# A change to a kernel

A Trainium2 kernel in raw Bass. Each change is traced through the code before it is run; then its result is given, and at the end why.

## The inputs

From the reference program:

~~~python
D_MODEL = 1024
BATCH = 1
SEQ = 256
DEPTH = 1
N_HEADS_A = 8
HEAD_DIM = 64
WIDTH_A = N_HEADS_A * HEAD_DIM
IDX_HEADS = 8
IDX_DIM = 64
TOPK_MAX = 256
N_HEADS_B = 8
WIDTH_B = N_HEADS_B * HEAD_DIM
N_BUCKETS = 32
MAX_DISTANCE = 128
PEER_HEADS = 8
N_KEYS = 128
N_EXPERTS = N_KEYS * N_KEYS
PEER_QDIM = 256
PEER_HALF = PEER_QDIM // 2
PEER_TOPK = 16
Q_BLOCK = 128
TOK_CHUNK = 128
EPS = 1e-6
IN_SPLIT_SIZES = (WIDTH_A, WIDTH_A, WIDTH_A,
                  IDX_HEADS * IDX_DIM, IDX_DIM, IDX_HEADS,
                  WIDTH_B, WIDTH_B, WIDTH_B,
                  D_MODEL, D_MODEL)
IN_WIDTH = 3 * WIDTH_A + IDX_HEADS * IDX_DIM + IDX_DIM + IDX_HEADS + 3 * WIDTH_B + 2 * D_MODEL
N_META = 16
NORM_EPS = 1e-6
SSM_WIDTH = D_MODEL // 2
SSM_GROUP = 16
SSM_GROUPS = SSM_WIDTH // SSM_GROUP
SSM_STATE = 64
ML_WIDTH = D_MODEL
ML_HEADS = 4
ML_HEAD_DIM = ML_WIDTH // ML_HEADS
ML_CHUNK = 64
ML_CONV = 4
ML_QKV_BLOCK = 4
PEER_NKEYS = 128
PEER_HALF_2 = PEER_QDIM // 2
def setup_inputs(seed=0):
    out = dict(first_inputs(seed))
    for name, value in second_inputs(seed + 1).items():
        if name != "x":
            out[name + "_2"] = value
    return out
def setup_inputs(seed=0):
    import zlib
    import numpy as np
    out = dict(_drawn_inputs(seed))
    spreads = {}
    factors = {'b_ada': 3.443,
     'norm1_g': 2.896,
     'norm2_g': 2.737,
     'ssm_a_re_2': 64.0,
     'ssm_a_im_2': 39.536,
     'ssm_log_dt_2': 43.128,
     'ssm_b_re_2': 52.456,
     'ssm_b_im_2': 51.352,
     'ssm_c_re_2': 52.552,
     'ssm_c_im_2': 50.632,
     'ssm_w_glu_2': 11.217,
     'ssm_b_glu_2': 191.916,
     'ml_conv_b_2': 3.104,
     'ml_norm_g_2': 4.787,
     'norm2_g_2': 5.036,
     'final_norm_g_2': 21.984,
     'ml_skip_2': 3.291}
    for name, (base, spread) in spreads.items():
        noise = np.random.default_rng([zlib.crc32(name.encode()), seed]).standard_normal(out[name].shape)
        drawn = base * np.exp(spread * noise) if base else spread * noise
        out[name] = __import__('jax').numpy.asarray(drawn.astype(out[name].dtype))
    for name, factor in factors.items():
        out[name] = (out[name] * factor).astype(out[name].dtype)
    return out
~~~

## The kernel

This version passes the check below. Parts that the changes do not touch are left out, as marked.

~~~python
import math
from contextlib import ExitStack
import numpy as np
import concourse.bass as bass
from concourse import mybir
F32 = mybir.dt.float32
I32 = mybir.dt.int32
U32 = mybir.dt.uint32
ALU = mybir.AluOpType
ACT = mybir.ActivationFunctionType
AX = mybir.AxisListType
P = 128
D = 1024
KD = D // P
TOK = 256
TT = TOK // P
META = 16
TALL = TOK + META
HEADS = 8
# ... lines 20 to 23 left out
BUCKETS = 32
PH = 8
PK = 16
NKEYS = 128
EPS = 1e-6
S5G, S5C, S5N = 32, 16, 64
MH, MDH = 4, 256
HALVES = 8
CHUNK = 2048
BANKS = 8
# ... lines 34 to 39 stand in the diff
NEG = -1.0e38
TAKEN = -3.0e38
BIG = 1.0e30
GRID = []
_at = 0
for _a, _b, _w in ((0, 1, 16), (1, 2, 8), (2, 4, 5), (4, 8, 3), (8, 16, 1)):
    GRID.append((_a, _b, _w, _at))
    _at += (_b - _a) * _w
# ... lines 48 to 54 stand in the diff
    _at += _c
NVEC = _at
DENSE_AT = {}
NDENSE = 0
LOADS = []
PHASE = {}
# ... lines 61 to 67 stand in the diff
        if chunks:
            DENSE_AT[name] = NDENSE
            for c in range(chunks):
                LOADS.append(("dense", NDENSE + c, unit, 2))
                unit += 2
            NDENSE += chunks
            continue
        order = [("u", e) for e in range(AHEAD)]
        for e in range(NKEYS):
# ... lines 77 to 83 left out
for _n, _l in enumerate(LOADS):
    ARRIVED.append(16 * sum(1 for _m in LOADS[:_n + 1] if _m[2] % HALVES == _l[2] % HALVES))
FREED_BY = []
# ... lines 87 to 92 left out
class Signal:
    def __init__(self, sem):
        self.sem, self.base = sem, CREDIT
    def at(self, n):
        return n + self.base
    def advance(self, n):
        self.base += n
class Chain:
    def __init__(self, eng, steps):
        self.eng, self.steps = eng, steps
# ... lines 103 to 105 left out
    def wait(self):
        self.eng.wait_ge(self.steps.sem, self.steps.base)
    def then(self, ins):
        self(ins)
        self.wait()
class K:
    pass
def load(k, sp, n):
    what, at, unit, size = LOADS[n]
# ... lines 115 to 121 left out
    sp.dma_start(dst, src).then_inc(k.w_loaded[slot], 16)
def refill(k, sp, n, used, counts):
    for c in range(n):
        gone = k.at + c
        for m in range(k.loaded, NLOADS):
            if FREED_BY[m] > gone:
                break
            sig, count = counts[c] if used is None else (used, counts[c])
            sp.wait_ge(sig.sem, sig.at(count))
            load(k, sp, m)
            k.loaded = m + 1
def arrived(k, eng, c):
    n = k.at + c
    slot = LOADS[n][2] % HALVES
    eng.wait_ge(k.w_loaded[slot], ARRIVED[n])
def chunk(k, c):
# ... lines 138 to 144 stand in the diff
    emptied = {"act": k.act_emptied, "dve": k.dve_emptied}
    def mine(j):
        return who if who != "alt" else ("act", "dve")[j % 2]
    with nc.Block() as block:
        @block.sync
        def _(sp):
            refill(k, sp, nchunks, k.tile_ready, [(c + 1) * tpc for c in range(nchunks)])
        @block.tensor
        def _(pe):
            for j in range(ntiles):
# ... lines 155 to 158 left out
                before, ahead = (j // 2, BANKS // 2) if who == "alt" else (j, BANKS)
                pe.wait_ge(emptied[mine(j)].sem, emptied[mine(j)].at(before - ahead + 1))
                out = k.bank[j % BANKS][:, 0:cols]
                n0 = (j % tpc) * P
                for kk in range(nk):
                    ins = nc.tensor.matmul(out, w[:, kk, n0:n0 + P], rhs(kk), start=kk == 0, stop=kk == nk - 1)
                ins.then_inc(k.tile_ready.sem, 1)
        def emptying(eng, name):
            for j in range(ntiles):
# ... lines 168 to 173 stand in the diff
                emptying(act, "act")
        if who != "act":
# ... lines 176 to 181 stand in the diff
        k.act_emptied.advance(ntiles // 2)
        k.dve_emptied.advance(ntiles // 2)
    else:
        emptied[who].advance(ntiles)
def copy_to(k, dst):
    def evac(name, i, ps):
        out = dst[:, bass.ds(i, 1), :].rearrange("p a n -> p (a n)")
        if name == "act":
            return k.nc.scalar.activation(out, ps, ACT.Copy)
        return k.nc.vector.tensor_copy(out, ps)
    return evac
def rmsnorm_t(k, src, cols, dst, gain, shift):
    nc = k.nc
    with ExitStack() as ctx:
        sq = ctx.enter_context(nc.sbuf_tensor(k.name("sq"), [P, KD, TALL], F32))
        rs = ctx.enter_context(nc.sbuf_tensor(k.name("rs"), [P, 2, TALL], F32))
        with nc.Block() as block:
            @block.vector
            def _(dve):
                ch = Chain(dve, k.dve_step)
                nc.vector.tensor_tensor(sq[:, :, 0:cols], src, src, ALU.mult).then_inc(k.sq_ready.sem, 1)
                dve.wait_ge(k.tile_ready.sem, k.tile_ready.at(1))
                ch.then(nc.vector.tensor_scalar(rs[:, 0, 0:cols], k.bank[0][:, 0:cols], 1.0 / D, EPS, ALU.mult, ALU.add))
                nc.vector.reciprocal(rs[:, 1, 0:cols], rs[:, 0, 0:cols]).then_inc(k.recip_ready.sem, 1)
                dve.wait_ge(k.act_emptied.sem, k.act_emptied.at(1))
                nc.vector.tensor_tensor(sq[:, :, 0:cols], src, rs[:, 0:1, 0:cols].broadcast_to([P, KD, cols]),
                                        ALU.mult).then_inc(k.sq_ready.sem, 1)
            @block.tensor
            def _(pe):
                pe.wait_ge(k.sq_ready.sem, k.sq_ready.at(1))
                for kk in range(KD):
                    ins = nc.tensor.matmul(k.bank[0][:, 0:cols], k.ones[:, :], sq[:, kk, 0:cols],
                                           start=kk == 0, stop=kk == KD - 1)
                ins.then_inc(k.tile_ready.sem, 1)
            @block.scalar
            def _(act):
                act.wait_ge(k.recip_ready.sem, k.recip_ready.at(1))
                nc.scalar.activation(rs[:, 0, 0:cols], rs[:, 1, 0:cols], ACT.Sqrt).then_inc(k.act_emptied.sem, 1)
                act.wait_ge(k.sq_ready.sem, k.sq_ready.at(2))
                for kk in range(KD):
                    nc.scalar.activation(dst[:, kk, :], sq[:, kk, 0:cols], ACT.Identity,
                                         scale=gain[:, kk:kk + 1],
                                         bias=0.0 if shift is None else shift[:, kk:kk + 1])
    k.sq_ready.advance(2)
# ... lines 226 to 269 stand in the diff
            refill(k, sp, 5, k.tile_ready, [2, 4, 6, 8, 10])
        @block.tensor
        def _(pe):
            for c in range(4):
                arrived(k, pe, c)
                w = chunk(k, c).rearrange("p (k n) -> p k n", k=KD)
                for tt in range(TT):
                    for kk in range(KD):
                        ins = nc.tensor.matmul(k.bank[2 * c + tt][:, 0:256], k.h[:, kk, tt * P:(tt + 1) * P], w[:, kk, :],
# ... lines 279 to 282 left out
            pe.wait_ge(k.act_emptied.sem, k.act_emptied.at(1))
# ... lines 284 to 294 left out
        def _(act):
            for c in range(4):
                act.wait_ge(k.tile_ready.sem, k.tile_ready.at(2 * c + 1))
                nc.scalar.activation(v[:, 0, c * 256:(c + 1) * 256], k.bank[2 * c][:, 0:256], ACT.Copy)\
                    .then_inc(k.act_emptied.sem, 1)
            act.wait_ge(k.tile_ready.sem, k.tile_ready.at(9))
            nc.scalar.activation(kit[:, :], k.bank[0][:, 0:TOK], ACT.Copy)
        @block.vector
        def _(dve):
            for c in range(4):
                dve.wait_ge(k.tile_ready.sem, k.tile_ready.at(2 * c + 2))
                nc.vector.tensor_copy(v[:, 1, c * 256:(c + 1) * 256], k.bank[2 * c + 1][:, 0:256])\
                    .then_inc(k.dve_emptied.sem, 1)
            dve.wait_ge(k.tile_ready.sem, k.tile_ready.at(10))
            nc.vector.tensor_scalar(wi[:, :], k.bank[1][:, 0:16], IDX_SCALE, None, ALU.mult)
# ... lines 310 to 313 left out
def position_bias(k, bias):
    nc = k.nc
    width = 3 * P
    with ExitStack() as ctx:
        row = ctx.enter_context(nc.sbuf_tensor("bias_row", [P, HEADS, width], F32))
        rel = ctx.enter_context(nc.sbuf_tensor("rel_spread", [BUCKETS, HEADS, P], F32))
        with nc.Block() as block:
            @block.tensor
            def _(pe):
                pe.wait_ge(k.dve_emptied.sem, k.dve_emptied.at(1))
                for h in range(HEADS):
                    nc.tensor.matmul(k.bank[h][:, 0:width], rel[:, h, :], k.onehot[:, :],
                                     start=True, stop=True).then_inc(k.tile_ready.sem, 1)
            @block.vector
            def _(dve):
                nc.vector.tensor_copy(rel[:, :, :], k.rel[:, :].unsqueeze(2).broadcast_to([BUCKETS, HEADS, P]))\
                    .then_inc(k.dve_emptied.sem, 1)
                for h in range(HEADS):
                    dve.wait_ge(k.tile_ready.sem, k.tile_ready.at(h + 1))
                    nc.vector.tensor_copy(row[:, h, :], k.bank[h][:, 0:width]).then_inc(k.dve_emptied.sem, 1)
            @block.gpsimd
            def _(pool):
                pool.wait_ge(k.dve_emptied.sem, k.dve_emptied.at(HEADS + 1))
                pool.dma_start(k.bias_dram, row[:, :, :]).then_inc(k.bias_dma, 16)
                pool.wait_ge(k.bias_dma, 16)
                src = bass.AP(k.bias_dram.tensor, P - 1, [[HEADS * width - 1, P], [width, HEADS], [1, 2 * P]])
                pool.dma_start(bias[:, :, :], src).then_inc(k.bias_dma, 16)
                pool.wait_ge(k.bias_dma, 32)
    k.tile_ready.advance(HEADS)
    k.dve_emptied.advance(HEADS + 1)
def index_selection(k, pt, kit, wi, bias0, bias1):
    nc = k.nc
    with ExitStack() as ctx:
        relu = ctx.enter_context(nc.sbuf_tensor("relu", [P, 4, TOK], F32))
        score = ctx.enter_context(nc.sbuf_tensor("score", [P, TT, TOK], F32))
        top = ctx.enter_context(nc.sbuf_tensor("top", [P, TT, 8], F32))
        mask = ctx.enter_context(nc.sbuf_tensor("negmask", [P, P], F32))
        items = [(tt, h) for tt in range(TT) for h in range(HEADS)]
        with nc.Block() as block:
            @block.tensor
            def _(pe):
                for n, (tt, h) in enumerate(items):
                    s, r = P * (tt + 1), slice(64 * (h % 2), 64 * (h % 2) + 64)
                    pe.wait_ge(k.act_emptied.sem, k.act_emptied.at(n - 3))
                    nc.tensor.matmul(k.bank[n % 4][:, 0:s], pt[r, 8 + h // 2, tt * P:(tt + 1) * P], kit[r, 0:s],
                                     start=True, stop=True).then_inc(k.tile_ready.sem, 1)
            @block.scalar
            def _(act):
                for n, (tt, h) in enumerate(items):
                    s = P * (tt + 1)
                    act.wait_ge(k.tile_ready.sem, k.tile_ready.at(n + 1))
                    act.wait_ge(k.dve_emptied.sem, k.dve_emptied.at(n - 3))
                    nc.scalar.activation(relu[:, n % 4, 0:s], k.bank[n % 4][:, 0:s], ACT.Relu)\
                        .then_inc(k.act_emptied.sem, 1)
            @block.vector
            def _(dve):
                ch = Chain(dve, k.dve_step)
                ch.then(nc.vector.tensor_scalar(mask[:, :], k.const[:, C_LOW], -NEG, NEG, ALU.mult, ALU.add))
                for n, (tt, h) in enumerate(items):
                    s = P * (tt + 1)
                    dve.wait_ge(k.act_emptied.sem, k.act_emptied.at(n + 1))
# ... lines 375 to 407 left out
def attentions(k, pt, v, bias0, bias1, yt):
# ... lines 409 to 412 left out
    with ExitStack() as ctx:
# ... lines 414 to 423 left out
        with nc.Block() as block:
            @block.tensor
            def _(pe):
                def scores(n):
                    kind, tt, h = items[n]
                    s, r = P * (tt + 1), slice(64 * (h % 2), 64 * (h % 2) + 64)
                    q, kk = (0, 4) if kind == 0 else (12, 16)
                    pe.wait_ge(prob.sem, prob.at(n - 1))
                    nc.tensor.matmul(k.bank[n % 2][:, 0:s], pt[r, q + h // 2, tt * P:(tt + 1) * P],
                                     pt[r, kk + h // 2, 0:s], start=True, stop=True).then_inc(qk.sem, 1)
                def values(n):
                    kind, tt, h = items[n]
                    pe.wait_ge(k.act_emptied.sem, k.act_emptied.at(n + 1))
# ... lines 437 to 444 left out
                for n, (kind, tt, h) in enumerate(items):
# ... lines 446 to 448 left out
                    pe.wait_ge(k.act_emptied.sem, k.act_emptied.at(n - 1))
# ... lines 450 to 452 left out
                    ins.then_inc(k.trans_ready.sem, 1)
# ... lines 454 to 457 left out
            def _(act):
                def copy(n):
                    kind, tt, h = items[n]
                    act.wait_ge(k.trans_ready.sem, k.trans_ready.at(n + 1))
                    act.wait_ge(k.tile_ready.sem, k.tile_ready.at(n - 1))
                    nc.scalar.activation(prt[:, n % 2, 0:tt + 1, :].rearrange("p a b -> p (a b)"),
                                         k.bank[2 + n % 2][:, 0:(tt + 1) * P], ACT.Copy)\
                        .then_inc(k.act_emptied.sem, 1)
                for n, (kind, tt, h) in enumerate(items):
                    s, b = P * (tt + 1), n % 2
                    beta, om = betas[:, b, :], oms[:, b, :]
                    if kind == 0:
                        act.wait_ge(k.sq_ready.sem, k.sq_ready.at(n + 1))
# ... lines 471 to 482 left out
            def _(dve):
# ... lines 484 to 493 left out
                for n, (kind, tt, h) in enumerate(items):
                    s, b = P * (tt + 1), n % 2
                    beta, om = betas[:, b, :], oms[:, b, :]
                    bias = (bias0, bias1)[tt]
                    if kind == 0:
# ... lines 499 to 501 left out
                        nc.vector.tensor_reduce(small[:, b, 0:1], lg[:, b, 0:s], AX.X, ALU.max, negate=True)\
                            .then_inc(k.sq_ready.sem, 1)
                        dve.wait_ge(mid.sem, mid.at(n + 1))
                        ch.then(nc.vector.reciprocal(small[:, b, 2:3], small[:, b, 1:2]))
                        dve.wait_ge(k.trans_ready.sem, k.trans_ready.at(n - 1))
                        nc.vector.tensor_scalar(pr[:, b, 0:s], ex[:, b, 0:s], small[:, b, 2:3], None, ALU.mult)\
                            .then_inc(prob.sem, 1)
                    else:
# ... lines 510 to 516 left out
                        dve.wait_ge(k.trans_ready.sem, k.trans_ready.at(n - 1))
# ... lines 518 to 522 left out
    for sig in (qk, mid, prob, k.trans_ready, k.tile_ready, k.act_emptied, k.dve_emptied):
        sig.advance(n_items)
    k.sq_ready.advance(n_items // 2)
def merge1(k, pt, yt, merged):
    nc = k.nc
    with ExitStack() as ctx:
        part = ctx.enter_context(nc.sbuf_tensor("part", [P, 4, TOK], F32))
        with nc.Block() as block:
            @block.sync
            def _(sp):
                refill(k, sp, 4, k.tile_ready, [4, 4, 8, 8])
# ... lines 534 to 548 left out
            def _(act):
                for side in range(2):
                    g = pt[:, 20 + 8 * side:28 + 8 * side, :]
                    nc.scalar.activation(g, g, ACT.Sigmoid).then_inc(k.recip_ready.sem, 1)
            @block.vector
            def _(dve):
                ch = Chain(dve, k.dve_step)
                dve.wait_ge(k.recip_ready.sem, k.recip_ready.at(2))
# ... lines 557 to 567 left out
def add_residual(k, gate):
    def evac(name, i, ps):
# ... lines 570 to 574 left out
def peer_select(k, picked, index, htok):
    nc = k.nc
    with ExitStack() as ctx:
# ... lines 578 to 583 left out
            def _(sp):
                refill(k, sp, 1, k.tile_ready, [8])
# ... lines 586 to 596 left out
            def _(act):
                for n in range(8):
                    act.wait_ge(k.tile_ready.sem, k.tile_ready.at(n + 1))
                    nc.scalar.activation(s[:, n // 4, 4 * (n % 4):4 * (n % 4) + 4, :].rearrange("p a n -> p (a n)"),
                                         k.bank[n][:, :], ACT.Copy)
# ... lines 602 to 610 left out
        top = sb("top_sum", [P, PH, PK])
# ... lines 612 to 616 left out
        with nc.Block() as block:
            @block.vector
            def _(dve):
                ch = Chain(dve, k.dve_step)
                for tt in range(TT):
# ... lines 622 to 664 left out
                    dve.nop().then_inc(k.sq_ready.sem, 1)
# ... lines 666 to 682 left out
                    dve.wait_ge(k.weights_ready.sem, k.weights_ready.at(tt + 1))
# ... lines 684 to 687 left out
                    nc.vector.tensor_tensor(gv, gv, tot[:, 1, :].unsqueeze(2).broadcast_to([P, PH, PK]), ALU.mult)\
                        .then_inc(k.probs_ready.sem, 1)
# ... lines 690 to 713 left out
        for sig in (k.sq_ready, k.weights_ready, k.tile_ready, k.probs_ready, k.trans_ready):
            sig.advance(TT)
def peer_gates(k, gates):
# ... lines 717 to 720 left out
    with ExitStack() as ctx:
        first = ctx.enter_context(nc.sbuf_tensor(k.name("first_hot"), [P, BUF, GROUP, NKEYS], F32))
# ... lines 723 to 748 left out
            def _(act):
                for g in range(ngroups):
                    b = g % BUF
                    act.wait_ge(used.sem, used.at(g + 1))
                    nc.scalar.activation(gates[:, :, g * GROUP:(g + 1) * GROUP],
                                         k.bank[b][:, :].rearrange("p (q n) -> p n q", q=GROUP), ACT.Copy)\
                        .then_inc(emptied.sem, 1)
    for sig in (hot, used, emptied):
# ... lines 757 to 761 left out
    T = slice(0, GATHERED)
# ... lines 763 to 780 left out
            def _(sp):
                refill(k, sp, 2 * NB, None, halves)
            @block.gpsimd
            def _(pool):
                for p in range(NP):
                    if p >= BUFFERS:
                        pool.wait_ge(added.sem, added.at(p - BUFFERS + 1))
                    pool.indirect_dma_start(rows[:, p % BUFFERS, :], None, table,
                                            bass.IndirectOffsetOnAxis(index[T, 0, p:p + 1], 0))\
                        .then_inc(k.row_dma[p % BUFFERS], 16)
# ... lines 791 to 886 left out
    for sig in (pre, geld, weighed, dotted, paired, added, carried):
# ... lines 888 to 892 left out
def s5_branch(k, ux, mixed, zg):
# ... lines 894 to 896 left out
    with ExitStack() as ctx:
# ... lines 898 to 907 left out
        load = k.s5_dma
        with nc.Block() as block:
            @block.gpsimd
            def _(pool):
                pool.dma_start(par[:, :, :], k.args["s5_par"]).then_inc(load, 16)
                pool.dma_start(cmat[:, :, :, :], k.args["s5_c"]).then_inc(load, 16)
# ... lines 914 to 971 left out
            def _(act):
                act.wait_ge(load, 32)
                nc.scalar.activation(tmp[:, 0, :], par[:, 2, :], ACT.Exp).then_inc(k.recip_ready.sem, 1)
                act.wait_ge(k.sq_ready.sem, k.sq_ready.at(1))
                nc.scalar.activation(phs[:, 1, :], tmp[:, 2, :], ACT.Sin).then_inc(k.recip_ready.sem, 1)
                nc.scalar.activation(tmp[:, 3, :], tmp[:, 2, :], ACT.Sin, scale=0.5).then_inc(k.recip_ready.sem, 1)
                nc.scalar.activation(tmp[:, 1, :], tmp[:, 1, :], ACT.Tanh).then_inc(k.recip_ready.sem, 1)
# ... lines 979 to 984 left out
            def _(act):
                nc.scalar.activation(y[:, :, :], y[:, :, :], ACT.Gelu_apprx_tanh)
        sg = sb("s5_gate", [P, 4, TOK])
        bias = k.vec("ssm_b_glu_2")
# ... lines 989 to 992 left out
            def _(dve):
                nc.vector.tensor_tensor(y[:, :, :], y[:, :, :], sg[:, :, :], ALU.mult)
        linear_t(k, KD, 4, lambda kk: y[:, kk, :], TOK,
                 lambda name, i, ps: nc.vector.tensor_tensor(mixed[:, i, :], ps, zg[:, 8 + i, :], ALU.mult), who="dve")
def s5_half(k, half, ux, rad, phs, cfold, y):
# ... lines 998 to 1000 left out
    with ExitStack() as ctx:
# ... lines 1002 to 1006 left out
        with ExitStack() as ctx2:
# ... lines 1008 to 1010 left out
            with nc.Block() as block:
                @block.gpsimd
                def _(pool):
                    pool.dma_start(bmat[:, :, :], k.args["s5_b"][half, :, :, :]).then_inc(k.s5_dma, 16)
                    pool.memset(cgrp[:, :, :, :], 0.0).then_inc(k.pool_step.sem, 1)
                    pool.wait_ge(k.pool_step.sem, k.pool_step.at(1))
                    for j in range(8):
                        ins = nc.gpsimd.tensor_copy(cgrp[:, :, j::8, S5C * j:S5C * (j + 1)], cfold[:, :, g0 + j:g0 + HG:8, :])
                        ins.then_inc(k.pool_step.sem, 1)
                @block.vector
                def _(dve):
                    ch = Chain(dve, k.dve_step)
                    dve.wait_ge(k.s5_dma, 48 + 16 * half)
# ... lines 1024 to 1095 left out
            def _(pool):
                for g in range(HG):
                    b = g % 2
                    pool.wait_ge(scanned.sem, scanned.at(g + 1))
                    pool.wait_ge(k.tile_ready.sem, k.tile_ready.at(g - 1))
                    for n in range(2):
                        nc.gpsimd.tensor_tensor(vv[:, b, n, :], z[:, b, :], rot[:, n, g, :], ALU.mult)\
                            .then_inc(rotated.sem, 1)
        for sig in (bu, bused, scanned, k.tile_ready):
            sig.advance(HG)
        rotated.advance(2 * HG)
def mlstm_branch(k, ux, mixed, zg):
    nc = k.nc
    xm = ux[:, 4:12, :]
    with ExitStack() as ctx:
# ... lines 1111 to 1121 left out
        with ExitStack() as ctx2:
            bd = ctx2.enter_context(nc.sbuf_tensor("ml_bd", [P, 3 * KD, P], F32))
            wbd = ctx2.enter_context(nc.sbuf_tensor("ml_wbd", [P, 3 * KD, 4], F32))
            with nc.Block() as block:
                @block.gpsimd
                def _(pool):
                    for dst, name in ((wbd[:, :, :], "ml_bd"), (wif[:, :, :], "ml_wif"), (bif[:, :], "ml_bif"),
                                      (sel[:, :, :], "sel")):
                        pool.dma_start(dst, k.args[name]).then_inc(k.ml_dma, 16)
                @block.vector
                def _(dve):
# ... lines 1133 to 1144 left out
                    dve.nop().then_inc(k.sq_ready.sem, 1)
                    dve.wait_ge(k.ml_dma, 64)
# ... lines 1147 to 1152 left out
                def _(act):
                    act.wait_ge(k.sq_ready.sem, k.sq_ready.at(1))
                    nc.scalar.activation(xc[:, :, :], xc[:, :, :], ACT.Silu)
            k.sq_ready.advance(1)
            tok_tiles = ((0, META), (META, META + P), (META + P, TALL))
            with nc.Block() as block:
# ... lines 1159 to 1175 left out
                def emptying(eng, side, copy, sig):
                    for m in range(side, 3 * KD, 2):
                        eng.wait_ge(k.tile_ready.sem, k.tile_ready.at(m + 1))
                        copy(qkv[:, m, :], k.bank[m % 4][:, 0:TALL]).then_inc(sig.sem, 1)
                    for n in range(side, 6, 2):
                        (t0, t1) = tok_tiles[n // 2]
                        eng.wait_ge(k.tile_ready.sem, k.tile_ready.at(3 * KD + n + 1))
                        copy(vn[0:t1 - t0, n // 2, side * 512:(side + 1) * 512], k.bank[4 + n % 4][0:t1 - t0, :])\
                            .then_inc(sig.sem, 1)
                @block.scalar
                def _(act):
                    emptying(act, 0, lambda o, i: nc.scalar.activation(o, i, ACT.Copy), k.act_emptied)
                @block.vector
                def _(dve):
                    emptying(dve, 1, lambda o, i: nc.vector.tensor_copy(o, i), k.dve_emptied)
# ... lines 1191 to 1194 left out
        with nc.Block() as block:
# ... lines 1196 to 1208 left out
            def _(dve):
# ... lines 1210 to 1214 left out
                nc.vector.scalar_tensor_tensor(R(2), R(1), -1.0, R(1), ALU.mult, ALU.max).then_inc(k.sq_ready.sem, 1)
                ch.then(nc.vector.tensor_scalar(R(1), R(1), 0.0, None, ALU.min))
                dve.wait_ge(k.recip_ready.sem, k.recip_ready.at(1))
# ... lines 1218 to 1228 left out
            def _(act):
                act.wait_ge(k.sq_ready.sem, k.sq_ready.at(1))
                nc.scalar.activation(R(3), R(2), ACT.Exp, scale=-1.0).then_inc(k.act_step.sem, 1)
                act.wait_ge(k.act_step.sem, k.act_step.at(1))
                nc.scalar.activation(R(3), R(3), ACT.Ln, bias=1.0).then_inc(k.recip_ready.sem, 1)
# ... lines 1234 to 1239 left out
        def evac(name, i, ps):
# ... lines 1241 to 1245 left out
            def _(dve):
                nc.vector.tensor_tensor(mixed[:, :, :], mixed[:, :, :], ht_out[:, :, :], ALU.add)
def mlstm_heads(k, xc, qkv, vn, sel, rows, wcol, zg, ht):
    nc = k.nc
    tiles = ((0, META, 0, False), (META, META + P, 0, True), (META + P, TALL, P, True))
    with ExitStack() as ctx:
# ... lines 1252 to 1260 left out
        with nc.Block() as block:
            @block.tensor
            def _(pe):
                def start(h):
                    pe.wait_ge(k.qk_ready.sem, k.qk_ready.at(h))
# ... lines 1266 to 1274 left out
                for h in range(MH):
                    pe.wait_ge(k.weights_ready.sem, k.weights_ready.at(h + 1))
                    pe.wait_ge(k.probs_ready.sem, k.probs_ready.at(h))
# ... lines 1278 to 1283 left out
                    ins.then_inc(k.trans_ready.sem, 1)
                    if h + 1 < MH:
                        start(h + 1)
                    pe.wait_ge(k.sq_ready.sem, k.sq_ready.at(h + 1))
                    for o in range(2):
                        ins = nc.tensor.matmul(k.bank[5][:, 256:512], k.ones[:, :], sqh[:, o, :], start=o == 0, stop=o == 1)
                    ins.then_inc(k.trans_ready.sem, 1)
            @block.scalar
            def _(act):
                ch = Chain(act, k.act_step)
                for h in range(MH):
                    b = h % 2
                    act.wait_ge(k.tile_ready.sem, k.tile_ready.at(2 * h + 1))
                    act.wait_ge(k.probs_ready.sem, k.probs_ready.at(h - 1))
                    nc.scalar.activation(floor[:, b, :], k.bank[1][:, 0:TOK], ACT.Exp).then_inc(k.act_emptied.sem, 1)
                    act.wait_ge(k.recip_ready.sem, k.recip_ready.at(2 * h + 1))
                    for n, (s0, s1, q0, _) in enumerate(tiles):
                        r = slice(0, s1 - s0)
                        nc.scalar.activation(dec[r, b, n, q0:], mb[r, b, n, q0:], ACT.Exp, scale=-1.0,
                                             bias=wcol[r, n, h:h + 1]).then_inc(k.act_emptied.sem, 1)
                    act.wait_ge(k.recip_ready.sem, k.recip_ready.at(2 * h + 2))
                    nc.scalar.activation(den[:, 2, :], den[:, 1, :], ACT.Sqrt).then_inc(k.act_emptied.sem, 1)
            @block.vector
            def _(dve):
                ch = Chain(dve, k.dve_step)
                ch.then(nc.vector.tensor_scalar(later[:, :], k.const[:, C_UP], -BIG, BIG, ALU.mult, ALU.add))
                for h in range(MH):
# ... lines 1311 to 1320 left out
                    dve.nop().then_inc(k.recip_ready.sem, 1)
                    dve.wait_ge(k.act_emptied.sem, k.act_emptied.at(5 * h + 4))
# ... lines 1323 to 1328 left out
                    dve.nop().then_inc(k.weights_ready.sem, 1)
                    dve.nop().then_inc(k.qk_ready.sem, 1)
                    dve.wait_ge(k.trans_ready.sem, k.trans_ready.at(2 * h + 1))
# ... lines 1332 to 1339 left out
                    nc.vector.tensor_tensor(sqh[:, :, :], hz[:, :, :], hz[:, :, :], ALU.mult).then_inc(k.sq_ready.sem, 1)
                    dve.wait_ge(k.trans_ready.sem, k.trans_ready.at(2 * h + 2))
                    ch.then(nc.vector.tensor_scalar(den[:, 0, :], k.bank[5][:, 256:512], 1.0 / MDH, EPS, ALU.mult, ALU.add))
                    nc.vector.reciprocal(den[:, 1, :], den[:, 0, :]).then_inc(k.recip_ready.sem, 1)
                    dve.wait_ge(k.act_emptied.sem, k.act_emptied.at(5 * h + 5))
# ... lines 1345 to 1350 left out
                    for o in range(2):
                        i = 2 * h + o
                        ch(nc.vector.scalar_tensor_tensor(ht[:, i, :], xc[:, i, META:], k.vec("ml_skip_2")[:, i:i + 1],
                                                          ht[:, i, :], ALU.mult, ALU.add))
                    ch.wait()
                    dve.nop().then_inc(k.probs_ready.sem, 1)
    k.tile_ready.advance(2 * MH)
    k.trans_ready.advance(2 * MH)
    k.act_emptied.advance(5 * MH)
    k.recip_ready.advance(2 * MH)
# ... lines 1361 to 1367 stand in the diff
    def name(n):
        k.names[n] = k.names.get(n, -1) + 1
        return f"{n}_{k.names[n]}"
    k.name = name
    with ExitStack() as ctx:
# ... lines 1373 to 1383 stand in the diff
        k.x = sb("x", [P, KD, TALL])
        k.h = sb("h", [P, KD, TALL])
        k.const = sb("const", [P, NCONST])
        k.onehot = sb("onehot", [BUCKETS, 3 * P])
        k.rel = sb("rel", [BUCKETS, HEADS])
        k.ones = sb("ones", [P, P])
        vecs = sb("vecs", [P, NVEC])
        k.vec = lambda n: vecs[:, VEC[n]]
# ... lines 1392 to 1418 stand in the diff
            with nc.Block() as block:
                @block.sync
                def _(sp):
                    sp.dma_start(out, src).then_inc(k.out_dma, 16)
                    sp.wait_ge(k.out_dma, 16)
            if stop is not None:
                with nc.Block() as block:
                    @block.sync
                    def _(sp):
# ... lines 1428 to 1437 stand in the diff
            v = sb1("values", [P, TT, D])
            kit = sb1("ki_t", [P, TOK])
# ... lines 1440 to 1448 stand in the diff
            if done("att"):
                return finish(yt[:, :, :])
            merge1(k, pt, yt, merged)
            linear_t(k, KD, KD, lambda kk: merged[:, kk, :], TOK, add_residual(k, k.mod[:, 2 * KD:3 * KD]), who="dve")
        if done("mix1"):
            return finish(real)
        rmsnorm_t(k, real, TOK, k.h[:, :, 0:TOK], k.gain[:, 1, :], k.mod[:, 3 * KD:4 * KD])
        peer(k, "1", ACT.Gelu, k.mod[:, 5 * KD:6 * KD])
# ... lines 1457 to 1462 left out
        with ExitStack() as ctx1:
            sb1 = lambda n, s: ctx1.enter_context(nc.sbuf_tensor(n, s, F32))
# ... lines 1465 to 1511 left out
    return c
def layout(a):
    a = {n: np.asarray(x) for n, x in a.items()}
    dense = np.zeros((NDENSE, P, CHUNK), np.float32)
    first = lambda name: DENSE_AT[name]
    def put(name, w):
        nk = w.shape[0] // P
        cols = CHUNK // nk
# ... lines 1520 to 1526 stand in the diff
    put("in1", np.concatenate([part(0), part(1), part(3), part(6), part(7), part(9), part(10)], 1))
    put("v1", np.concatenate([part(2), part(8)], 1))
    ki = dense[first("ki")].reshape(P, KD, 256)
    for at, i in ((0, 4), (64, 4), (128, 5)):
        ki[:, :, at:at + part(i).shape[1]] = part(i).reshape(KD, P, -1).transpose(1, 0, 2)
    c0 = first("projab")
    for half in range(2):
        for side, n in enumerate(("w_proj_a", "w_proj_b")):
# ... lines 1535 to 1543 left out
    put("in2", a["w_in_2"][0])
    put("glu", a["ssm_w_glu_2"][0])
    put("ssmout", a["w_ssm_out_2"][0])
    put("mlout", a["w_ml_out_2"][0])
    put("out2", a["w_out_2"][0])
    vecs = np.empty((P, NVEC), np.float32)
    for n, s in VEC.items():
        vecs[:, s] = a[n].reshape(-1, P).T
    twice = lambda x: np.concatenate([x, x], 0)
# ... lines 1553 to 1558 stand in the diff
        "meta_t": np.ascontiguousarray(a["meta_tokens_2"].T.reshape(KD, P, META).transpose(1, 0, 2)),
        "const": constants(),
        "onehot": buckets(),
        "rel_bias": a["rel_bias"],
        "s5_par": np.ascontiguousarray(twice(np.stack(
            [a["ssm_a_re_2"][0].T, a["ssm_a_im_2"][0].T, np.broadcast_to(a["ssm_log_dt_2"][0][None], (S5N, S5G))], 1))),
        "s5_c": np.ascontiguousarray(twice(np.stack(
            [a["ssm_c_re_2"][0].transpose(2, 0, 1), a["ssm_c_im_2"][0].transpose(2, 0, 1)], 1))),
        "s5_b": np.ascontiguousarray(b.reshape(2, 2, P, 2 * S5N).transpose(0, 2, 1, 3)),
# ... lines 1568 to 1573 left out
def kernel(**inputs):
# ... lines 1575 to 1578 left out
    args = {n: nc.dram_tensor(f"in_{n}", x.shape, F32, kind="ExternalInput").ap() for n, x in arrays.items()}
# ... lines 1580 to 1583 left out
~~~

## The check

Each version is built for the chip and then run in the instruction-level simulator with its race detector on. The run must end, and the outputs must be finite and agree with the reference within bounds. A version can fail by a data race, a semaphore race, a deadlock, NaN or inf, wrong values, a read of memory that it has not written, or a refusal by the build. The simulator fills memory that was never written with NaN and refuses most reads of bytes that still belong to an earlier tile.

## Change 1, to the kernel above

~~~diff
--- before.py
+++ after.py
@@ -34,6 +34,9 @@
 GATHERED = 96
 DENSE = TOK - GATHERED
 AHEAD = 2
+ADA_TILES = 6 * KD
+ADA_SLOTS = 8
+ADA_FIRST = 2 * KD
 BUFFERS = 4
 NEXPERTS = NKEYS * NKEYS
 CREDIT = 8
@@ -48,7 +51,7 @@
 NCAND = _at
 VEC = {}
 _at = 0
-for _n, _c in (("c", 8), ("b_ada", 48), ("norm1_g", 8), ("norm2_g", 8), ("final_g", 8), ("norm1_g_2", 8),
+for _n, _c in (("b_ada", 48), ("norm1_g", 8), ("norm2_g", 8), ("final_g", 8), ("norm1_g_2", 8),
                ("ssm_d_2", 4), ("ssm_b_glu_2", 4), ("ml_conv_w_2", 32), ("ml_conv_b_2", 8), ("ml_norm_g_2", 8),
                ("ml_skip_2", 8), ("norm2_g_2", 8), ("final_norm_g_2", 8)):
     VEC[_n] = slice(_at, _at + _c)
@@ -61,7 +64,7 @@
 def plan():
     global NDENSE
     unit = 0
-    for name, chunks in (("ada", 24), ("in1", 18), ("v1", 4), ("ki", 1), ("projab", 4), ("out1", 4), ("wq1", 8), ("keys1", 1),
+    for name, chunks in (("in1", 18), ("v1", 4), ("ki", 1), ("projab", 4), ("out1", 4), ("wq1", 8), ("keys1", 1),
                          ("uv1", 0), ("in2", 18), ("glu", 1), ("ssmout", 2), ("mlout", 4), ("out2", 4),
                          ("wq2", 8), ("keys2", 1), ("uv2", 0)):
         PHASE[name] = len(LOADS)
@@ -138,7 +141,7 @@
     _, _, unit, size = LOADS[k.at + c]
     slot = unit % HALVES
     return k.ring[:, slot:slot + size, :].rearrange("p a n -> p (a n)")
-def linear_t(k, ntiles, nk, rhs, cols, evac, who="alt"):
+def linear_t(k, ntiles, nk, rhs, cols, evac, who="alt", between=None, on_pool=None):
     nc = k.nc
     tpc = CHUNK // (nk * P)
     nchunks = ntiles // tpc
@@ -168,6 +171,8 @@
                 if mine(j) == name:
                     eng.wait_ge(k.tile_ready.sem, k.tile_ready.at(j + 1))
                     evac(name, j, k.bank[j % BANKS][:, 0:cols]).then_inc(emptied[name].sem, 1)
+                    if name == "dve" and between is not None:
+                        between(eng, j)
         if who != "dve":
             @block.scalar
             def _(act):
@@ -176,6 +181,10 @@
             @block.vector
             def _(dve):
                 emptying(dve, "dve")
+        if on_pool is not None:
+            @block.gpsimd
+            def _(pool):
+                on_pool(pool)
     k.at += nchunks
     k.tile_ready.advance(ntiles)
     if who == "alt":
@@ -226,44 +235,109 @@
     k.tile_ready.advance(1)
     k.recip_ready.advance(1)
     k.act_emptied.advance(1)
-def modulation(k):
-    nc = k.nc
+def ada_load(k, eng, c):
+    eng.dma_start(k.ada[:, c % ADA_SLOTS, :, :], k.args["ada"][:, 2 * c:2 * c + 2, :])\
+        .then_inc(k.ada_loaded[c] if c < ADA_SLOTS else k.ada_more[c % ADA_SLOTS], 16)
+def ada_column(k, dve, j):
+    c = j // 2
+    if j % 2 == 0:
+        if c < ADA_SLOTS:
+            dve.wait_ge(k.ada_loaded[c], 16)
+        else:
+            dve.wait_ge(k.ada_more[c % ADA_SLOTS], 16 * (c // ADA_SLOTS))
+    w = k.ada[:, c % ADA_SLOTS, j % 2, :]
+    k.nc.vector.tensor_tensor_reduce(w, w, k.cond[:, :], 1.0, 0.0, ALU.mult, ALU.add, k.mod[:, j:j + 1])\
+        .then_inc(k.ada_done.sem, 1)
+def ada_finish(k, dve, ch, j0, j1):
+    dve.wait_ge(k.ada_done.sem, k.ada_done.at(j1))
+    ch.then(k.nc.vector.tensor_tensor(k.mod[:, j0:j1], k.mod[:, j0:j1], k.vec("b_ada")[:, j0:j1], ALU.add))
+def opening(k, vecs):
+    nc, args = k.nc, k.args
     with ExitStack() as ctx:
-        cond = ctx.enter_context(nc.sbuf_tensor("cond", [P, KD], F32))
-        ntiles = 6 * KD
+        sq = ctx.enter_context(nc.sbuf_tensor(k.name("sq"), [P, KD, TOK], F32))
+        rs = ctx.enter_context(nc.sbuf_tensor(k.name("rs"), [P, 2, TOK], F32))
+        x = k.x[:, :, META:]
         with nc.Block() as block:
             @block.sync
             def _(sp):
-                refill(k, sp, ntiles // 2, k.w_used, [c + 1 for c in range(ntiles // 2)])
+                sp.dma_start(k.x[:, :, META:], args["x_t"]).then_inc(k.x_dma, 16)
+                for c in range(ADA_SLOTS):
+                    ada_load(k, sp, c)
+                while FREED_BY[k.loaded] < 0:
+                    load(k, sp, k.loaded)
+                    k.loaded += 1
             @block.scalar
             def _(act):
-                nc.scalar.activation(cond[:, :], k.vec("c"), ACT.Silu).then_inc(k.recip_ready.sem, 1)
+                act.dma_start(k.cond[:, :], bass.AP(args["c_row"].tensor, 0, [[0, P], [1, D]])).then_inc(k.cond_dma, 16)
+                act.dma_start(vecs[:, :], args["vecs"]).then_inc(k.const_dma, 16)
+                act.dma_start(k.x[:, :, 0:META], args["meta_t"]).then_inc(k.const_dma, 16)
+                act.dma_start(k.const[:, :], args["const"]).then_inc(k.const_dma, 16)
+                act.dma_start(k.onehot[:, :], args["onehot"]).then_inc(k.const_dma, 16)
+                act.dma_start(k.rel[:, :], args["rel_bias"]).then_inc(k.const_dma, 16)
+                act.wait_ge(k.cond_dma, 16)
+                nc.scalar.activation(k.cond[:, :], k.cond[:, :], ACT.Silu).then_inc(k.act_step.sem, 1)
+                act.wait_ge(k.recip_ready.sem, k.recip_ready.at(1))
+                nc.scalar.activation(rs[:, 0, :], rs[:, 1, :], ACT.Sqrt).then_inc(k.act_emptied.sem, 1)
+                act.wait_ge(k.sq_ready.sem, k.sq_ready.at(2))
+                act.wait_ge(k.weights_ready.sem, k.weights_ready.at(1))
+                for kk in range(KD):
+                    nc.scalar.activation(k.h[:, kk, 0:TOK], sq[:, kk, :], ACT.Identity,
+                                         scale=k.gain[:, 0, kk:kk + 1], bias=k.mod[:, kk:kk + 1])
+                act.wait_ge(k.const_dma, 80)
+            @block.gpsimd
+            def _(pool):
+                pool.memset(k.ones[:, :], 1.0).then_inc(k.probs_ready.sem, 1)
+                for n in SIGNALS:
+                    pool.sem_inc(k.counters[n].sem, CREDIT)
             @block.tensor
             def _(pe):
-                pe.wait_ge(k.recip_ready.sem, k.recip_ready.at(1))
-                for j in range(ntiles):
-                    if j % 2 == 0:
-                        arrived(k, pe, j // 2)
-                    w = chunk(k, j // 2).rearrange("p (k n) -> p k n", k=KD)
-                    for kk in range(KD):
-                        ins = nc.tensor.matmul(k.bank[0][:, j:j + 1], w[:, kk, (j % 2) * P:(j % 2 + 1) * P],
-                                               cond[:, kk:kk + 1], start=kk == 0, stop=kk == KD - 1)
-                    if j % 2:
-                        ins.then_inc(k.w_used.sem, 1)
+                pe.wait_ge(k.probs_ready.sem, k.probs_ready.at(1))
+                pe.wait_ge(k.sq_ready.sem, k.sq_ready.at(1))
+                for kk in range(KD):
+                    ins = nc.tensor.matmul(k.bank[0][:, 0:TOK], k.ones[:, :], sq[:, kk, :], start=kk == 0, stop=kk == KD - 1)
+                ins.then_inc(k.tile_ready.sem, 1)
             @block.vector
             def _(dve):
                 ch = Chain(dve, k.dve_step)
-                dve.wait_ge(k.w_used.sem, k.w_used.at(ntiles // 2))
-                ch.then(nc.vector.tensor_tensor(k.mod[:, :], k.bank[0][:, 0:ntiles], k.vec("b_ada"), ALU.add))
-                for n, g in ((0, "norm1_g"), (1, "norm2_g")):
-                    nc.vector.scalar_tensor_tensor(k.gain[:, n, :], k.mod[:, (3 * n + 1) * KD:(3 * n + 2) * KD], 1.0,
-                                                   k.vec(g), ALU.add, ALU.mult)
-    k.recip_ready.advance(1)
-    k.w_used.advance(ntiles // 2)
-    k.at += ntiles // 2
+                dve.wait_ge(k.x_dma, 16)
+                nc.vector.tensor_tensor(sq[:, :, :], x, x, ALU.mult).then_inc(k.sq_ready.sem, 1)
+                dve.wait_ge(k.act_step.sem, k.act_step.at(1))
+                for j in range(4):
+                    ada_column(k, dve, j)
+                dve.wait_ge(k.tile_ready.sem, k.tile_ready.at(1))
+                ch.then(nc.vector.tensor_scalar(rs[:, 0, :], k.bank[0][:, 0:TOK], 1.0 / D, EPS, ALU.mult, ALU.add))
+                nc.vector.reciprocal(rs[:, 1, :], rs[:, 0, :]).then_inc(k.recip_ready.sem, 1)
+                for j in range(4, 8):
+                    ada_column(k, dve, j)
+                dve.wait_ge(k.act_emptied.sem, k.act_emptied.at(1))
+                nc.vector.tensor_tensor(sq[:, :, :], x, rs[:, 0:1, :].broadcast_to([P, KD, TOK]), ALU.mult)\
+                    .then_inc(k.sq_ready.sem, 1)
+                for j in range(8, ADA_FIRST):
+                    ada_column(k, dve, j)
+                dve.wait_ge(k.const_dma, 80)
+                ada_finish(k, dve, ch, 0, ADA_FIRST)
+                nc.vector.scalar_tensor_tensor(k.gain[:, 0, :], k.mod[:, KD:2 * KD], 1.0, k.vec("norm1_g"), ALU.add, ALU.mult)\
+                    .then_inc(k.weights_ready.sem, 1)
+    k.sq_ready.advance(2)
+    for sig in (k.act_step, k.recip_ready, k.act_emptied, k.weights_ready, k.probs_ready, k.tile_ready):
+        sig.advance(1)
 def block1_projections(k, pt, v, kit, wi):
     nc = k.nc
-    linear_t(k, 36, KD, lambda kk: k.h[:, kk, 0:TOK], TOK, copy_to(k, pt))
+    def between(dve, i):
+        j = ADA_FIRST + 2 * (i // 2)
+        if j < ADA_TILES:
+            ada_column(k, dve, j)
+            ada_column(k, dve, j + 1)
+        if j + 2 == ADA_TILES:
+            ch = Chain(dve, k.dve_step)
+            ada_finish(k, dve, ch, ADA_FIRST, ADA_TILES)
+            ch.then(nc.vector.scalar_tensor_tensor(k.gain[:, 1, :], k.mod[:, 4 * KD:5 * KD], 1.0, k.vec("norm2_g"),
+                                                   ALU.add, ALU.mult))
+    def on_pool(pool):
+        for c in range(ADA_SLOTS, ADA_TILES // 2):
+            pool.wait_ge(k.ada_done.sem, k.ada_done.at(2 * (c - ADA_SLOTS) + 2))
+            ada_load(k, pool, c)
+    linear_t(k, 36, KD, lambda kk: k.h[:, kk, 0:TOK], TOK, copy_to(k, pt), between=between, on_pool=on_pool)
     with nc.Block() as block:
         @block.sync
         def _(sp):
@@ -1361,7 +1435,7 @@
     for sig in (k.weights_ready, k.qk_ready, k.sq_ready, k.probs_ready):
         sig.advance(MH)
 SIGNALS = ("w_used", "tile_ready", "act_emptied", "dve_emptied", "dve_step", "act_step", "pool_step", "sq_ready",
-           "recip_ready", "qk_ready", "weights_ready", "probs_ready", "trans_ready")
+           "recip_ready", "qk_ready", "weights_ready", "probs_ready", "trans_ready", "ada_done")
 def build(nc, args, out, stop=None):
     k = K()
     k.nc, k.args, k.at, k.loaded, k.rows_taken, k.names = nc, args, 0, 0, 0, {}
@@ -1373,11 +1447,13 @@
         sb = lambda n, s, d=F32: ctx.enter_context(nc.sbuf_tensor(n, s, d))
         k.counters = {n: Signal(ctx.enter_context(nc.semaphore(n))) for n in SIGNALS}
         (k.w_used, k.tile_ready, k.act_emptied, k.dve_emptied, k.dve_step, k.act_step, k.pool_step, k.sq_ready,
-         k.recip_ready, k.qk_ready, k.weights_ready, k.probs_ready, k.trans_ready) = (k.counters[n] for n in SIGNALS)
+         k.recip_ready, k.qk_ready, k.weights_ready, k.probs_ready, k.trans_ready, k.ada_done) = (k.counters[n] for n in SIGNALS)
         k.w_loaded = [ctx.enter_context(nc.semaphore(f"w_loaded{i}")) for i in range(HALVES)]
+        k.ada_loaded = [ctx.enter_context(nc.semaphore(f"ada_loaded{i}")) for i in range(ADA_SLOTS)]
+        k.ada_more = [ctx.enter_context(nc.semaphore(f"ada_more{i}")) for i in range(ADA_SLOTS)]
         k.row_dma = [ctx.enter_context(nc.semaphore(f"row_dma{i}")) for i in range(BUFFERS)]
-        k.const_dma, k.x_dma, k.bias_dma, k.s5_dma, k.ml_dma, k.out_dma = (
-            ctx.enter_context(nc.semaphore(n)) for n in ("const_dma", "x_dma", "bias_dma", "s5_dma", "ml_dma", "out_dma"))
+        k.cond_dma, k.const_dma, k.x_dma, k.bias_dma, k.s5_dma, k.ml_dma, k.out_dma = (
+            ctx.enter_context(nc.semaphore(n)) for n in ("cond_dma", "const_dma", "x_dma", "bias_dma", "s5_dma", "ml_dma", "out_dma"))
         k.bank = [ctx.enter_context(nc.psum_tensor(f"bank{i}", [P, 512], F32)) for i in range(BANKS)]
         k.bias_dram = nc.dram_tensor("bias_rows", (P, HEADS, 3 * P), F32, kind="Internal").ap()
         k.ring = sb("ring", [P, HALVES, D])
@@ -1392,27 +1468,6 @@
         k.mod = sb("mod", [P, 6 * KD])
         k.gain = sb("gain", [P, 2, KD])
         k.choice = sb("choice", [P, 3, TOK])
-        with nc.Block() as block:
-            @block.sync
-            def _(sp):
-                sp.dma_start(vecs[:, :], args["vecs"]).then_inc(k.const_dma, 16)
-                while FREED_BY[k.loaded] < 0:
-                    load(k, sp, k.loaded)
-                    k.loaded += 1
-            @block.scalar
-            def _(act):
-                act.dma_start(k.x[:, :, META:], args["x_t"]).then_inc(k.x_dma, 16)
-                act.dma_start(k.x[:, :, 0:META], args["meta_t"]).then_inc(k.x_dma, 16)
-                act.dma_start(k.const[:, :], args["const"]).then_inc(k.const_dma, 16)
-                act.dma_start(k.onehot[:, :], args["onehot"]).then_inc(k.const_dma, 16)
-                act.dma_start(k.rel[:, :], args["rel_bias"]).then_inc(k.const_dma, 16)
-                act.wait_ge(k.const_dma, 64)
-                act.wait_ge(k.x_dma, 32)
-            @block.gpsimd
-            def _(pool):
-                pool.memset(k.ones[:, :], 1.0)
-                for n in SIGNALS:
-                    pool.sem_inc(k.counters[n].sem, CREDIT)
         def done(what):
             return stop == what
         def finish(src):
@@ -1428,10 +1483,6 @@
                         for m in range(max(0, k.loaded - HALVES), k.loaded):
                             sp.wait_ge(k.w_loaded[LOADS[m][2] % HALVES], ARRIVED[m])
         real = k.x[:, :, META:]
-        modulation(k)
-        rmsnorm_t(k, real, TOK, k.h[:, :, 0:TOK], k.gain[:, 0, :], k.mod[:, 0:KD])
-        if done("norm1"):
-            return finish(k.h[:, :, 0:TOK])
         with ExitStack() as ctx1:
             sb1 = lambda n, s: ctx1.enter_context(nc.sbuf_tensor(n, s, F32))
             pt = sb1("proj_t", [P, 36, TOK])
@@ -1440,9 +1491,15 @@
             wi = sb1("wi", [P, 16])
             bias0 = sb1("bias0", [P, HEADS, P])
             bias1 = sb1("bias1", [P, HEADS, 2 * P])
+            with ExitStack() as ctx2:
+                k.ada = ctx2.enter_context(nc.sbuf_tensor("ada", [P, ADA_SLOTS, 2, D], F32))
+                k.cond = ctx2.enter_context(nc.sbuf_tensor("cond", [P, D], F32))
+                opening(k, vecs)
+                if done("norm1"):
+                    return finish(k.h[:, :, 0:TOK])
+                block1_projections(k, pt, v, kit, wi)
             yt = sb1("y_t", [P, KD, TOK])
             merged = sb1("merged", [P, KD, TOK])
-            block1_projections(k, pt, v, kit, wi)
             position_bias(k, bias1)
             index_selection(k, pt, kit, wi, bias0, bias1)
             attentions(k, pt, v, bias0, bias1, yt)
@@ -1520,7 +1577,6 @@
         c0 = first(name) if isinstance(name, str) else name
         n = w.shape[1] // cols
         dense[c0:c0 + n].reshape(n, P, nk, cols)[:] = w.reshape(nk, P, n, cols).transpose(2, 1, 0, 3)
-    put("ada", a["w_ada"][0])
     w = a["w_in"][0]
     o = np.cumsum([0, 512, 512, 512, 512, 64, 8, 512, 512, 512, 1024, 1024])
     part = lambda i: w[:, o[i]:o[i + 1]]
@@ -1553,6 +1609,8 @@
     b = np.concatenate([a["ssm_b_re_2"][0].transpose(0, 2, 1), a["ssm_b_im_2"][0].transpose(0, 2, 1)], 2)
     return {
         "dense": dense,
+        "ada": np.ascontiguousarray(a["w_ada"][0].T.reshape(ADA_TILES, P, D).transpose(1, 0, 2)),
+        "c_row": np.ascontiguousarray(a["c"].reshape(1, D)),
         **tables,
         "vecs": vecs,
         "x_t": np.ascontiguousarray(a["x"][0].T.reshape(KD, P, TOK).transpose(1, 0, 2)),
~~~

### Trace

1. Hunks in order.
- Constants: ADA_TILES = 48, ADA_SLOTS = 8, ADA_FIRST = 16.
- VEC loses "c"; every later vecs slice moves down 8 columns.
- `plan` loses 24 "ada" chunks; LOADS, units and DENSE_AT shift.
- `linear_t` gains `between` (Vector) and `on_pool` (GpSimd).
- `modulation` goes; `ada_load`, `ada_column`, `ada_finish` and `opening` come: k.ada, k.cond, k.mod, k.gain, sq, rs, bank 0, many signals.
- `block1_projections` passes both hooks.
- SIGNALS gains ada_done; new semaphores ada_loaded[8], ada_more[8], cond_dma.
- The initial load block is removed and its work moved into `opening`.
- k.ada and k.cond live in ctx2; yt and merged are allocated after it.
- `layout` drops put("ada") and adds arrays "ada" and "c_row".

2. Plan shift. The removed 24 chunks took 48 units, and 48 % 8 = 0, so every remaining load keeps its ring slot. k.at starts at 0, which is now "in1", and `opening` does not advance it. `linear_t(k, 36, KD, ...)` has tpc = 2048/1024 = 2 and nchunks = 18, equal to the "in1" entry. The first loads come from `while FREED_BY[k.loaded] < 0`, as before, and the PE waits through w_loaded. Consistent, as far as the left-out FREED_BY lines only follow LOADS.

3. Do credits now race? `pool.sem_inc(k.counters[n].sem, CREDIT)` runs in the same block as the first users. Each use in hand:
- probs_ready: memset +1, Pool +8; PE waits 9, which needs both.
- sq_ready: PE waits 9. Could two Vector increments stand in for something? Only 2 exist, and 8 + 2 = 10. The second follows act_emptied, which follows recip_ready, tile_ready and this PE wait. So 9 means credit plus the first.
- sq_ready at 10 needs credit and both.
- act_step, recip_ready, act_emptied, tile_ready, weights_ready: one +1 each, waits at 9, all needed.
- dve_step: each `ch.then` waits for credit plus all steps so far.
- ada_done: `at(16)` = 24 = 8 + 16, everything.
Each of these waits asks for the credit and every increment that can have been made by then, so none can be met without credit, and none can be met by a different subset. Advances match: sq_ready 2, six others 1.

4. Does the Pool complete the credits independently? It waits for nothing, so there is no cycle.

5. x and constants. DVE waits `k.x_dma, 16`; exactly one DMA increments x_dma now, on the real columns. meta_t, vecs, const, onehot and rel_bias each add 16 to const_dma, 80 in all; DVE waits 80 before vecs is read in `ada_finish`, and ACT waits 80 before the block ends. The later phases see all five landed. k.ones is read by PE after probs_ready 9, which is the memset's own completion.

6. cond. The ACT-queue DMA fills all 128 partitions from `[[0, P], [1, D]]`, a repeated source, which is allowed. ACT waits cond_dma 16, applies Silu in place and increments act_step; DVE waits 9 before column 0. Closed.

7. Norm chain. DVE writes sq, PE reads it, tile_ready 9. DVE scales bank 0 into rs[0] with a chain wait, then the reciprocal into rs[1]. ACT waits recip_ready and writes rs[0], whose last reader is that reciprocal. DVE waits act_emptied, rewrites sq after PE finished (tile_ready was waited), and increments sq_ready. Columns 4 to 7 in between touch only k.ada, cond and mod. ACT then waits sq_ready 10 and weights_ready 9 before reading sq, gain and mod 0:8. The Trainium skill's Vector page warns that same-engine read-after-write is unsafe without a semaphore: `ada_finish` waits ada_done before reading mod, its `ch.then` waits before gain reads mod[8:16]. Closed.

8. Opening columns. j = 0..15 use c = 0..7, slots 0..7, each with its own ada_loaded at 16. j = 0: slot 0 row 0; j = 7: c = 3, row 1; j = 15: c = 7, row 1. In-place product w over w is elementwise and aligned; two SBUF inputs and the output all start at partition 0, so the quadrant hang does not apply. Operands and accumulator output are FP32.

9. Columns inside `linear_t`. who = "alt", so DVE takes odd i = 1, 3, ..., 35. i = 1 gives j = 16, 17 (c = 8, slot 0, ada_more[0] ≥ 16). i = 17 gives j = 32, 33 (c = 16, ada_more[0] ≥ 32). i = 31 gives j = 46, 47 (c = 23, ada_more[7] ≥ 32), then j + 2 = 48 triggers `ada_finish(16, 48)` waiting 8 + 48 = 56. i = 33, 35 give j = 48, 50: nothing. All 32 remaining columns run exactly once. The gain for norm2 reads mod[32:40] after the chain wait.

10. Slot reuse. Pool loads c = 8..15 after ada_done ≥ 10, 12, ..., 24, already reached in `opening`. c = 16 waits 8 + 18 = 26: columns 16 and 17, the users of slot 0, are complete, including the in-place write. c = 23 waits 8 + 32 = 40: columns 30, 31, slot 7. Can the increments of two DMAs on ada_more[0] mix, a hazard the skill's DMA page describes for two in flight? The c = 16 DMA is issued only after column 16 completed, and that column waited for 16. Not two in flight.

11. Deadlock in `linear_t`? DVE waits ada_more for c = 16 at i = 17. Pool's wait for c = 16 is columns 16, 17, done at i = 1. PE stalls on banks while DVE waits, but Pool's DMAs depend on DVE columns eight chunks earlier only. No cycle.

12. Values. "ada" is w_ada.T reshaped (48, 128, 1024) then transposed to [p, j, d] = w[d, 128j + p]; summed with silu(c)[d] this gives mod[p, j], the same position the old matmul filled. b_ada is added once to 0:16 and once to 16:48. Summation order differs from the PE, only at FP32 rounding.

13. Space in the opening, per partition. Persistent: ring 32768, x and h 17408, onehot 1536, rel 32, ones 512, vecs 160·4 = 640, mod 192, gain 64, choice 3072: 56224. Block 1: pt 36864, v 8192, kit 1024, wi 64, bias0 4096, bias1 8192: 58432. ada 65536 and cond 4096: 69632. sq 8192 and rs 2048: 10240. Total 194528, against about 208 KiB; about 18,300 remain for const, whose width is left out. A const of about 4600 columns would be needed to overflow.

14. Reuse of ada's bytes by yt: every ada DMA was waited on by a Vector column, and the `ada_finish` wait covers the last columns. No write remains in flight. x_dma waits elsewhere and w_used uses elsewhere, if any, are in left-out lines.

15. Forecast. Orders, counts and layouts close. The riskiest new access is the Pool reload of a k.ada slot under in-place Vector writes, closed by `pool.wait_ge(k.ada_done.sem, k.ada_done.at(2 * (c - ADA_SLOTS) + 2))`. Next is the credit given in the same block, closed by each wait needing the full sum. What remains is the acceptance of `tensor_tensor_reduce` with these positional arguments, on which the Trainium skill does not say. A pass is expected.

Verdict before the run: it passes the check (chance of passing: 82 in 100).

### Result

The version passed the check. It also gave the right result on a Trainium2 chip.

## Why change 1 passed

A near version was refused by the build:

~~~text
AssertionError: ran out of SBUF while allocating tensor bias_row (dt.float32[128, 8, 384]); need 12288B, have 9056B (base=220288, top=229344)
  line 1635, in kernel: build(nc, args, out)
  line 1499, in build: position_bias(k, bias1)
  line 389, in position_bias: row = ctx.enter_context(nc.sbuf_tensor("bias_row", [P, HEADS, width], F32))
~~~

From that version to this one (the hunks that bear on the fault; 4 others are left out):

~~~diff
--- before.py
+++ after.py
@@ -1480,10 +1484,4 @@
                             sp.wait_ge(k.w_loaded[LOADS[m][2] % HALVES], ARRIVED[m])
         real = k.x[:, :, META:]
-        ctx0 = ctx.enter_context(ExitStack())
-        k.ada = ctx0.enter_context(nc.sbuf_tensor("ada", [P, ADA_SLOTS, 2, D], F32))
-        k.cond = ctx0.enter_context(nc.sbuf_tensor("cond", [P, D], F32))
-        opening(k, vecs)
-        if done("norm1"):
-            return finish(k.h[:, :, 0:TOK])
         with ExitStack() as ctx1:
             sb1 = lambda n, s: ctx1.enter_context(nc.sbuf_tensor(n, s, F32))
@@ -1494,7 +1492,13 @@
             bias0 = sb1("bias0", [P, HEADS, P])
             bias1 = sb1("bias1", [P, HEADS, 2 * P])
+            with ExitStack() as ctx2:
+                k.ada = ctx2.enter_context(nc.sbuf_tensor("ada", [P, ADA_SLOTS, 2, D], F32))
+                k.cond = ctx2.enter_context(nc.sbuf_tensor("cond", [P, D], F32))
+                opening(k, vecs)
+                if done("norm1"):
+                    return finish(k.h[:, :, 0:TOK])
+                block1_projections(k, pt, v, kit, wi)
             yt = sb1("y_t", [P, KD, TOK])
             merged = sb1("merged", [P, KD, TOK])
-            block1_projections(k, pt, v, kit, wi)
             position_bias(k, bias1)
             index_selection(k, pt, kit, wi, bias0, bias1)
~~~

The change could most easily have broken on SBUF space. `k.ada` takes 8·2·1024·4 = 65536 bytes per partition and `k.cond` 4096, together 69632. They are needed only for `opening` and `block1_projections`. `with ExitStack() as ctx2:` frees both before `yt`, `merged` and `position_bias` allocate.

The near version entered them through `ctx0`, itself entered on `ctx`, so they stayed allocated. Its message gives base 220288 and top 229344: 9056 bytes free, while `bias_row` needs 8·384·4 = 12288. With 69632 released, the same point has base 150656 and 78688 bytes free. `bias_row` and `rel_spread` (4096) take 16384 of that.

The deciding rule is the allocator's limit, which comes from the message. The Trainium skill's SBUF page puts usable space near 208 KiB (212992). This build's top is 229344.

Reusing the bytes is safe by the code. Every load of `k.ada` is waited for before a column reads it. `ada_finish(k, dve, ch, ADA_FIRST, ADA_TILES)` then waits for `ada_done` at 8 + 48 = 56, which covers the last in-place write.

The trace in hindsight. The forecast was right. Steps 9, 10 and 14 carried it: all 32 later columns run, slots reload only after use, and nothing is in flight when the bytes are handed on.

The build's top is 229344. The near base of 220288, less 200672 for the printed tensors, leaves 19616 for `const` and any offset. The opening peak is then 194528 + 19616 = 214144, 15200 below that top.

Step 13 summed only the opening and never tested `position_bias` without the release. The pass settles the doubt over building `tensor_tensor_reduce`. Step 2 rested on left-out `FREED_BY` lines and step 13 on the left-out width of `const`.

To carry over. When a change adds large SBUF tensors for early phases, find the scope that frees them, sum the allocations live at each later phase as well as at the new one, and take both base and top from the build's own message where one is given.
